# A change to a kernel

A Trainium2 kernel in Tile. Each change is traced through the code before it is run; then its result is given, and at the end why.

## The inputs

From the reference program:

~~~python
D_MODEL = 1024
BATCH = 1
SEQ = 256
DEPTH = 1
HEAD_DIM = 64
N_HEADS_A = D_MODEL // (2 * HEAD_DIM)
N_HEADS_B = D_MODEL // (2 * HEAD_DIM)
WIDTH_A = N_HEADS_A * HEAD_DIM
WIDTH_B = N_HEADS_B * HEAD_DIM
MIX_WIDTH = WIDTH_A + WIDTH_B
N_IDX_HEADS = 8
IDX_DIM = 64
TOPK_MAX = 256
D_FF = 2816
N_BUCKETS = 32
MAX_DISTANCE = 128
SPARSE_BLOCK = 32
SB_BLOCK = 128
N_SUBLAYERS = 3
N_MOD = 3 * N_SUBLAYERS
EPS = 1e-6
IN_SIZES = [WIDTH_A, WIDTH_A, WIDTH_A, N_IDX_HEADS * IDX_DIM, IDX_DIM, N_IDX_HEADS,
            WIDTH_B, WIDTH_B, WIDTH_B]
IN_COLS = sum(IN_SIZES)
IN_SPLITS = list(np.cumsum(IN_SIZES)[:-1])
FOURIER_GROUPS = 4
FOURIER_WIDTH = D_MODEL // 2
FOURIER_GROUP_DIM = FOURIER_WIDTH // FOURIER_GROUPS
MLA_HEADS = 8
QK_NOPE_DIM = 64
QK_ROPE_DIM = 32
V_HEAD_DIM = (D_MODEL // 2) // MLA_HEADS
Q_LORA_RANK = 384
KV_LORA_RANK = 256
Q_BLOCK = 128
ROPE_THETA = 10000.0
NORM_EPS = 1e-6
N_ADA = 9
SPLIT_1 = FOURIER_WIDTH
SPLIT_2 = SPLIT_1 + Q_LORA_RANK
def setup_inputs(seed=0):
    out = dict(first_inputs(seed))
    for name, value in second_inputs(seed + 1).items():
        if name != "x":
            out[name + "_2"] = value
    return out
def setup_inputs(seed=0):
    import zlib
    import numpy as np
    out = dict(_drawn_inputs(seed))
    spreads = {}
    factors = {'g_out_a': 5.218,
     'g_out_b': 5.179,
     'ada_b_2': 4.914,
     'ffn1_norm_2': 8.0,
     'mix_norm_2': 8.0,
     'q_norm_2': 8.0,
     'w_q_up_2': 8.0,
     'kv_norm_2': 8.0,
     'w_kv_up_2': 3.713,
     'w_mla_out_2': 3.765,
     'ffn2_norm_2': 55.033,
     'final_norm_2': 8.753}
    for name, (base, spread) in spreads.items():
        noise = np.random.default_rng([zlib.crc32(name.encode()), seed]).standard_normal(out[name].shape)
        drawn = base * np.exp(spread * noise) if base else spread * noise
        out[name] = __import__('jax').numpy.asarray(drawn.astype(out[name].dtype))
    for name, factor in factors.items():
        out[name] = (out[name] * factor).astype(out[name].dtype)
    return out
~~~

## The kernel

This version passes the check below. Parts that the changes do not touch are left out, as marked.

~~~python
import math
from contextlib import ExitStack
import numpy as np
import concourse.bass as bass
import concourse.bass_isa as bass_isa
import concourse.tile as tile
from concourse import mybir
from concourse._compat import with_exitstack
F32 = mybir.dt.float32
F32R = mybir.dt.float32r
I32 = mybir.dt.int32
AF = mybir.ActivationFunctionType
OP = mybir.AluOpType
AX = mybir.AxisListType
D = 1024
S = 256
DFF = 2816
NB = DFF // 256
EPS = 1e-6
BIG = 1.0e30
LOW = -3.0e38
TAKEN = -3.3e38
PIECES = 10
RAWS = 3
class Piece:
    def __init__(self, chunk, lo, n):
        self.chunk, self.lo, self.n = chunk, lo, n
        self.left = chunk.users
        self.h = self.l = None
class Chunk:
    def __init__(self, srcs, a, n, per, users):
        self.srcs, self.a, self.n, self.users = srcs, a, n, users
        self.raw = None
        self.pieces = [Piece(self, i, min(per, a - i)) for i in range(0, a, per)]
        self.steps = len(self.pieces)
class AdaChunk:
    def __init__(self, src, vec, k0):
        self.srcs, self.a, self.n = [(src, 0, 1024)], 2, 1024
        self.vec, self.k0 = vec, k0
        self.raw = None
        self.steps = 2
class Vec:
    def __init__(self, blk, col, kind, g=None, factor=1.0, first=False):
        self.blk, self.col, self.kind, self.g, self.factor, self.first = blk, col, kind, g, factor, first
        self.acc = None
        self.nxt = None
        self.ready = False
@with_exitstack
def body(ctx: ExitStack, tc: tile.TileContext, I, K, out, upto=99):
    nc = tc.nc
    PE, ACT, DVE, POOL = nc.tensor, nc.scalar, nc.vector, nc.gpsimd
    cnt = [0]
    def T(pool, shape, dt, tag):
        cnt[0] += 1
        return pool.tile(shape, dt, tag=tag, name=f"{tag}_{cnt[0]}")
    const = ctx.enter_context(tc.tile_pool(name="const", bufs=1))
    rawp = ctx.enter_context(tc.tile_pool(name="rawp", bufs=RAWS))
    wp = ctx.enter_context(tc.tile_pool(name="wp", bufs=PIECES))
    accp = ctx.enter_context(tc.tile_pool(name="accp", bufs=2))
    modp = ctx.enter_context(tc.tile_pool(name="modp", bufs=1))
    nrm = ctx.enter_context(tc.tile_pool(name="nrm", bufs=2))
    ps = ctx.enter_context(tc.tile_pool(name="ps", bufs=2, space=bass.MemoryType.PSUM))
    dram = ctx.enter_context(tc.tile_pool(name="dram", bufs=1, space=bass.MemoryType.DRAM))
    def bank(tag):
        cnt[0] += 1
        return ps.tile([128, 512], F32, tag=tag, name=f"{tag}_{cnt[0]}", bufs=4 if tag == "acc" else 2)
    ctx.enter_context(tc.manual_schedule())
    h = const.tile([128, 2, D], F32, name="h")
    nTh = const.tile([128, 2, 8, 128], F32R, name="nTh")
    nTl = const.tile([128, 2, 8, 128], F32R, name="nTl")
    ident = const.tile([128, 128], F32, name="ident")
    mhalf = const.tile([128, 1], F32, name="mhalf")
    cvec = const.tile([128, 2, 8], F32, name="cvec")
    cosb = const.tile([128, 2, 16], F32, name="cosb")
    sinb = const.tile([128, 2, 16], F32, name="sinb")
    def rows(ap, k0, a, c0, n):
        return ap[k0 * 128:(k0 + a) * 128, c0:c0 + n].rearrange("(k p) c -> p k c", p=128)
    W = {}
    def gu_chunks(key, b, g, u):
        cs = [Chunk([(rows(g, k0, 4, b * 256, 256), 0, 256), (rows(u, k0, 4, b * 256, 256), 256, 256)],
                    4, 512, 2, 2) for k0 in (0, 4)]
        W[key, "gu", b] = [p for c in cs for p in c.pieces]
        return cs
    def mat_chunks(key, ap, kt, c0, n, users, k00=0):
        step = max(1, 2048 // n)
        per = max(1, 1024 // n)
        cs = []
        for k0 in range(0, kt, step):
            a = min(step, kt - k0)
            cs.append(Chunk([(rows(ap, k00 + k0, a, c0, n), 0, n)], a, n, per, users))
        W[key] = [p for c in cs for p in c.pieces]
        return cs
    def ffn_chunks(key, g, u, d):
        dcs = [mat_chunks((key, "d", b), d[b * 256:(b + 1) * 256], 2, 0, 1024, 2) for b in range(NB)]
        gcs = [gu_chunks(key, b, g, u) for b in range(NB)]
        order = gcs[0] + gcs[1] + dcs[0] + dcs[1]
        for b in range(2, NB):
            order += gcs[b] + dcs[b]
        return order
    ada = (I["w_ada"], I["ada_w_2"])
    adb = (I["b_ada"], I["ada_b_2"])
    gpre = [I["g_pre"][i:i + 1] for i in range(3)] + [I["ffn1_norm_2"], I["mix_norm_2"], I["ffn2_norm_2"]]
    gpost = [I["g_post"][i:i + 1] for i in range(3)]
    gfac = [16.0, 32.0, 16.0, 0.5, 0.5, 0.5]
    vecs = {}
    for p in range(6):
        blk, i = divmod(p, 3)
        vecs["S", p] = Vec(blk, 3 * i, "S", first=p == 0)
        vecs["A", p] = Vec(blk, 3 * i + 1, "A", gpre[p], first=p == 0)
        vecs["G", p] = Vec(blk, 3 * i + 2, "G", gpost[i] if blk == 0 else None, gfac[p])
    vorder = [("S", 0), ("A", 0)]
    phase_vecs = []
    for p in range(6):
        v = [("G", p)] + ([("S", p + 1), ("A", p + 1)] if p < 5 else [])
        phase_vecs.append(v)
        vorder += v
    for a, b in zip(vorder, vorder[1:]):
        vecs[a].nxt = vecs[b]
    def ada_chunks(v):
        return [AdaChunk(rows(ada[v.blk], 2 * j, 2, v.col * 1024, 1024), v, 2 * j) for j in range(4)]
    w1, w2 = I["w_in"], I["w_in_2"]
    phase_w = []
    phase_w.append(ffn_chunks("f0", I["w_ffn_gate"][0], I["w_ffn_up"][0], I["w_ffn_down"][0]))
    phase_w.append(
        mat_chunks("va", w1, 8, 1024, 512, 2) + mat_chunks("vb", w1, 8, 3144, 512, 2)
# ... lines 126 to 132 left out
    phase_w.append(
# ... lines 134 to 139 left out
        + mat_chunks("wm", I["w_mla_out_2"], 4, 0, 1024, 2)
        + mat_chunks("wo2", I["w_out_2"], 8, 0, 1024, 2))
    phase_w.append(ffn_chunks("f3", I["ffn2_w_gate_2"], I["ffn2_w_up_2"], I["ffn2_w_down_2"]))
    def spread(ws, as_):
        out, done = [], 0
        for i, c in enumerate(ws):
            out.append(c)
            want = min(len(as_), (i + 1) * len(as_) * 16 // (15 * len(ws)))
            while done < want:
                out.append(as_[done])
                done += 1
        return out
    loads = ada_chunks(vecs["S", 0]) + ada_chunks(vecs["A", 0])
    for p in range(min(6, upto)):
        loads += spread(phase_w[p], [c for v in phase_vecs[p] for c in ada_chunks(vecs[v])])
    items = []
    hold = []
    for c in loads:
        steps = [(c, i) for i in range(c.steps)]
        if isinstance(c, AdaChunk) and not c.vec.first:
            items.append(steps[0])
            hold.append(steps[1])
        else:
            for s in steps:
                items.append(s)
                if hold:
                    items.append(hold.pop(0))
    items += hold
    st = {"load": 0, "item": 0, "live": 0, "raw": 0}
    def load_more():
        while st["load"] < len(loads) and st["raw"] < RAWS:
            c = loads[st["load"]]
            c.raw = T(rawp, [128, 2048], F32, "raw")
            v = c.raw[:, :c.a * c.n].rearrange("p (a n) -> p a n", n=c.n)
            for src, o, n in c.srcs:
                nc.sync.dma_start(v[:, :, o:o + n], src)
            c.view = v
            c.todo = c.steps
            st["load"] += 1
            st["raw"] += 1
# ... lines 180 to 184 left out
    jobs = []
    calm = [False]
    def vec_init(v):
        settle()
        v.acc = T(accp, [128, 1024], F32, "acc")
        POOL.memset(v.acc, 0.0)
        nc.sync.dma_start(v.acc[0:1, :], adb[v.blk][:, v.col * 1024:(v.col + 1) * 1024])
    mod = {}
    def vec_finish(v):
        def reduce(q):
            if q == 0:
                v.m = mod[v.kind] = T(modp, [128, 1024], F32, "mod" + v.kind)
            cs = slice(q * 256, (q + 1) * 256)
            POOL.partition_all_reduce(v.m[:, cs], v.acc[:, cs], 128, bass_isa.ReduceOp.add)
            if q == 3 and v.g is not None:
                nc.sync.dma_start(v.acc, v.g.partition_broadcast(128))
        def scale(q):
            m = v.m[:, q * 256:(q + 1) * 256]
            if v.kind == "A":
                POOL.tensor_scalar(m, m, 1.0, 32.0, op0=OP.add, op1=OP.mult)
            else:
                POOL.tensor_scalar(m, m, v.factor, 1.0, op0=OP.mult, op1=OP.mult)
            if v.g is not None:
                POOL.tensor_tensor(m, m, v.acc[:, q * 256:(q + 1) * 256], op=OP.mult)
        v.ready = True
        for q in range(4):
            jobs.append(lambda q=q: reduce(q))
        if v.kind != "S":
            for q in range(4):
                jobs.append(lambda q=q: scale(q))
    def settle(n=99):
        while n > 0 and jobs:
            jobs.pop(0)()
            n -= 1
    def step():
        c, i = items[st["item"]]
        if isinstance(c, AdaChunk):
            v, k = c.vec, c.k0 + i
            DVE.scalar_tensor_tensor(v.acc, c.view[:, i, :], cvec[:, v.blk, k:k + 1], v.acc,
                                     op0=OP.mult, op1=OP.add)
            if k == 4 and v.nxt is not None and v.nxt.acc is None:
                vec_init(v.nxt)
            if k == 7 and not v.first:
                vec_finish(v)
            r = 0
        else:
            p = c.pieces[i]
            sz = p.n * c.n
            src = c.view[:, p.lo:p.lo + p.n, :]
            hi = T(wp, [128, 1024], F32R, "wh")[:, :sz].rearrange("p (a n) -> p a n", n=c.n)
            lo = T(wp, [128, 1024], F32R, "wl")[:, :sz].rearrange("p (a n) -> p a n", n=c.n)
            ACT.activation(hi, src, AF.Copy)
            DVE.tensor_tensor(lo, src, hi.bitcast(F32), op=OP.subtract)
            p.h, p.l = hi, lo
            st["live"] += 1
            r = 1
        st["item"] += 1
        finished(c)
        return r
    def blocked():
        if st["item"] >= len(items):
            return True
        c, i = items[st["item"]]
        return not isinstance(c, AdaChunk) and st["live"] >= PIECES
    def tick(n=1):
        while n > 0 and not blocked():
            n -= step()
        if calm[0]:
            settle(1)
    phase = [0]
    def close():
        calm[0] = False
        for v in phase_vecs[phase[0]]:
            while not vecs[v].ready:
                assert not blocked(), "modulation waits for room"
                step()
        settle()
        phase[0] += 1
    def need(p):
        while p.h is None:
            assert not blocked(), "weights wait for room"
            step()
    def done(p):
        p.left -= 1
        if p.left == 0:
            st["live"] -= 1
    def mm3(o, ah, al, bh, bl, first, last):
        PE.matmul(o, ah, bh, start=first, stop=False)
        PE.matmul(o, al, bh, start=False, stop=False)
        PE.matmul(o, ah, bl, start=False, stop=last)
    def run(gen, n):
        for _ in range(n):
            if next(gen, "end") == "end":
                return False
        return True
    def drain(gen):
        for _ in gen:
            pass
    def rstd_of(ssum, add):
        v = T(nrm, [128, 1], F32, "ms")
        r = T(nrm, [128, 1], F32, "rs")
        DVE.tensor_scalar(v, ssum[:, 0:1], ssum[:, 1:2], add, op0=OP.add, op1=OP.add)
        POOL.tensor_tensor(r, v, mhalf, op=OP.pow)
        return r
    def squares(src, ssum, c, n=512):
        cnt[0] += 1
        junk = nrm.tile([128, 512], F32, tag="junk", name=f"junk_{cnt[0]}", bufs=1)
        ACT.activation(junk[:, :n], src, AF.Square, accum_out=ssum[:, c:c + 1])
# ... lines 293 to 298 left out
    def update(t, accs, post):
        G = mod["G"]
        if post:
            ssum = T(nrm, [128, 2], F32, "ss")
            for c in range(2):
                squares(accs[c], ssum, c)
            r = rstd_of(ssum, 1024 * EPS)
            yield
        s2 = T(nrm, [128, 2], F32, "ss")
        for c in range(2):
            cs = slice(c * 512, (c + 1) * 512)
            u = T(nrm, [128, 512], F32, "u")
            if post:
                DVE.scalar_tensor_tensor(u, accs[c], r, G[:, cs], op0=OP.mult, op1=OP.mult)
            else:
                DVE.tensor_tensor(u, accs[c], G[:, cs], op=OP.mult)
            DVE.tensor_tensor(h[:, t, cs], h[:, t, cs], u, op=OP.add)
            squares(h[:, t, cs], s2, c)
        yield
        rst[t] = rstd_of(s2, 1024 * EPS)
        yield
    def modulated(t):
        r = rst[t]
        pts = {}
        for q in range(5):
            if q < 4:
                cs = slice(q * 256, (q + 1) * 256)
                xq = T(nrm, [128, 256], F32, "xq")
                DVE.scalar_tensor_tensor(xq, h[:, t, cs], r, mod["A"][:, cs], op0=OP.mult, op1=OP.mult)
                DVE.tensor_tensor(xq, xq, mod["S"][:, cs], op=OP.add)
                pts[q] = bank("tr")
                for i in range(2):
                    PE.transpose(pts[q][:, i * 128:(i + 1) * 128], xq[:, i * 128:(i + 1) * 128], ident)
            if q > 0:
                split_T(nTh[:, t, 2 * q - 2:2 * q, :], nTl[:, t, 2 * q - 2:2 * q, :], pts.pop(q - 1), 256)
    def split_T(hi, lo, pt, n):
        src = pt[:, :n].rearrange("p (a b) -> p a b", b=128)
        ACT.activation(hi, src, AF.Copy)
        DVE.tensor_tensor(lo, src, hi.bitcast(F32), op=OP.subtract)
    def ffn(key, post, opening):
        with tc.tile_pool(name=key, bufs=2) as fp:
            acc = {}
            gus, hts = {}, {}
            def gu(t, b, j0, j1, tk=True):
                if j0 == 0:
                    gus[t, b] = bank("gu")
                o = gus[t, b]
                for j in range(j0, j1):
                    p = W[key, "gu", b][j]
                    need(p)
                    for kk in range(2):
                        k = 2 * j + kk
                        mm3(o, nTh[:, t, k, :], nTl[:, t, k, :], p.h[:, kk, :], p.l[:, kk, :], k == 0, k == 7)
                    done(p)
                if j1 == 4:
                    sg = T(fp, [128, 256], F32, "sg")
                    ACT.activation(sg, o[:, 0:256], AF.Silu)
                    hh = T(fp, [128, 256], F32, f"hh{t}")
                    DVE.tensor_tensor(hh, sg, o[:, 256:512], op=OP.mult)
                    hts[t, b] = hh
                if tk:
                    tick()
            def tr(t, b):
                hh = hts[t, b]
                pt = bank("tr")
                for i in range(2):
                    PE.transpose(pt[:, i * 128:(i + 1) * 128], hh[:, i * 128:(i + 1) * 128], ident)
                cnt[0] += 1
                hi = fp.tile([128, 2, 128], F32R, tag=f"hth{t}", name=f"hth{cnt[0]}", bufs=3)
                lo = fp.tile([128, 2, 128], F32R, tag=f"htl{t}", name=f"htl{cnt[0]}", bufs=3)
                split_T(hi, lo, pt, 256)
                hts[t, b] = hi, lo
            def dn(t, b, tk=True):
                if b == 0:
                    acc[t] = [bank("acc"), bank("acc")]
                hi, lo = hts.pop((t, b))
                for kk in range(2):
                    p = W[key, "d", b][kk]
                    need(p)
                    for c in range(2):
                        cs = slice(c * 512, (c + 1) * 512)
                        mm3(acc[t][c], hi[:, kk, :], lo[:, kk, :], p.h[:, 0, cs], p.l[:, 0, cs],
                            b == 0 and kk == 0, b == NB - 1 and kk == 1)
                    done(p)
                if tk:
                    tick()
            gu(0, 0, 0, 2), gu(0, 0, 2, 4), gu(0, 1, 0, 2), tr(0, 0), gu(0, 1, 2, 4)
            opening()
            dn(0, 0), gu(1, 0, 0, 2), tr(0, 1), gu(1, 0, 2, 4), dn(0, 1)
            gu(1, 1, 0, 2), tr(1, 0), gu(1, 1, 2, 4), dn(1, 0)
            for b in range(2, NB - 1):
                calm[0] = b < NB - 2
                gu(0, b, 0, 2), tr(1, b - 1), gu(0, b, 2, 4)
                if b - 1 < NB - 3:
                    dn(1, b - 1)
                gu(1, b, 0, 2), tr(0, b), gu(1, b, 2, 4), dn(0, b)
            b = NB - 1
            close()
            gu(0, b, 0, 2), tr(1, b - 1), gu(0, b, 2, 4)
            gu(1, b, 0, 2), tr(0, b), gu(1, b, 2, 3), dn(0, b)
            fin0 = update(0, acc[0], post)
            run(fin0, 1)
            gu(1, b, 3, 4)
            run(fin0, 1)
            dn(1, b - 2)
            run(fin0, 1)
            tr(1, b), dn(1, b - 1), dn(1, b)
            drain(fin0)
            return acc[1]
    for t in range(2):
        ACT.dma_start(h[:, t, :], I["x"][t * 128:(t + 1) * 128, :])
    craw = const.tile([128, 2, 8], F32, name="craw")
    for i, nme in enumerate(("c", "c_2")):
        ACT.dma_start(craw[:, i, :], I[nme].rearrange("o (k p) -> p (o k)", p=128))
    ACT.activation(cvec, craw, AF.Silu)
    POOL.memset(ident, 0.0)
    POOL.affine_select(out=ident, in_=ident, compare_op=OP.not_equal, fill=1.0, base=0,
                       pattern=[[-1, 128]], channel_multiplier=1)
    POOL.memset(mhalf, -0.5)
    vec_init(vecs["S", 0])
    vec_init(vecs["A", 0])
    load_more()
    with tc.tile_pool(name="start", bufs=1) as sp:
        gB = T(sp, [128, 1024], F32, "gB")
        POOL.dma_start(gB, vecs["A", 0].g.partition_broadcast(128))
        POOL.tensor_scalar(gB, gB, 32.0, 1.0, op0=OP.mult, op1=OP.mult)
        ones = T(sp, [128, 128], F32, "ones")
        POOL.memset(ones, 1.0)
        posi = T(sp, [128, 2], I32, "posi")
        POOL.dma_start(posi, I["positions_2"].rearrange("o (t p) -> p (o t)", p=128))
        invf = T(sp, [128, 16], F32, "invf")
# ... lines 430 to 438 left out
        kk = T(sp, [128, 2, 2, 16], F32, "kk")
# ... lines 440 to 442 left out
        DVE.tensor_scalar(kk, kk, rnd, None, op0=OP.add)
        DVE.tensor_scalar(kk, kk, rnd, None, op0=OP.subtract)
# ... lines 445 to 448 left out
        for cc in (c1, c2, c3):
# ... lines 450 to 453 left out
        ACT.activation(sinb, ang[:, 0], AF.Sin)
        ACT.activation(cosb, ang[:, 1], AF.Sin)
        def first_mod(v):
            m = T(modp, [128, 1024], F32, "mod" + v.kind)
            for c in range(2):
                cs = slice(c * 512, (c + 1) * 512)
                p = bank("acc")
                PE.matmul(p, ones, v.acc[:, cs], start=True, stop=True)
                if v.kind == "S":
                    ACT.activation(m[:, cs], p, AF.Copy)
                else:
                    DVE.scalar_tensor_tensor(m[:, cs], p, 1.0, gB[:, cs], op0=OP.add, op1=OP.mult)
            mod[v.kind] = m
        for _ in range(8):
            step()
        first_mod(vecs["S", 0])
        for _ in range(8):
            step()
        first_mod(vecs["A", 0])
        modulated(0)
    def between(acc, post):
        modulated(0)
        fin1 = update(1, acc, post)
        drain(fin1)
        return lambda: modulated(1)
    def leave():
        for t in range(2):
            nc.sync.dma_start(out[t * 128:(t + 1) * 128, :], h[:, t, :])
    acc = ffn("f0", True, lambda: modulated(1))
    if upto == 1:
        drain(update(1, acc, True))
        leave()
        return
    opening = between(acc, True)
    def unit(t, key, n, o):
        k = 0
        for p in W[key]:
            need(p)
            for kk in range(p.n):
                mm3(o, nTh[:, t, k, :], nTl[:, t, k, :], p.h[:, kk, :], p.l[:, kk, :], k == 0, k == 7)
                k += 1
                if k % 4 == 0 and n > 256:
                    tick()
            done(p)
        tick()
    def stationary(key, dst, scale):
        for ct in range(4):
            if ct % 2 == 0:
# ... lines 502 to 518 left out
            yield
    def out_part(t, accs, key, oh, ol, first, last):
        n = len(W[key])
        for k, p in enumerate(W[key]):
            need(p)
            for c in range(2):
                cs = slice(c * 512, (c + 1) * 512)
                mm3(accs[c], oh(t, k), ol(t, k), p.h[:, 0, cs], p.l[:, 0, cs], first and k == 0, last and k == n - 1)
            done(p)
            if k % 2:
                tick()
            yield
    def mix1(opening):
        with tc.tile_pool(name="m4", bufs=8) as m4, tc.tile_pool(name="m1", bufs=1) as m1, \
                tc.tile_pool(name="m2", bufs=4) as m2:
            big = lambda shape, dt=F32: T(m4, shape, dt, "m4")
# ... lines 535 to 564 left out
            wi = T(m1, [128, 2, 8], F32, "wi")
            def proj_v(t, key, dst):
                o = bank("gu")
                unit(t, key, 512, o)
                ACT.activation(dst[:, t, :], o, AF.Copy)
            def proj_ki(t):
                o = bank("gu")
                unit(t, "kiwi", 72, o[:, :72])
                ssum = T(nrm, [128, 2], F32, "ss")
                squares(o[:, 0:64], ssum, 0, 64)
                v = T(nrm, [128, 1], F32, "ms")
                r = T(nrm, [128, 1], F32, "rs")
                DVE.tensor_scalar(v, ssum[:, 0:1], 1.0 / 64, EPS, op0=OP.mult, op1=OP.add)
                POOL.tensor_tensor(r, v, mhalf, op=OP.pow)
                kin = tmp(128)
                for i in range(2):
                    DVE.scalar_tensor_tensor(kin[:, i * 64:(i + 1) * 64], o[:, 0:64], r, gk, op0=OP.mult, op1=OP.mult)
                DVE.tensor_scalar(wi[:, t, :], o[:, 64:72], float(512 ** -0.5), None, op0=OP.mult)
                return kin
            def ki_T(t, kin):
                pt = bank("tr")
                PE.transpose(pt[:, :128], kin, ident)
                ACT.activation(kiT[:, t * 128:(t + 1) * 128], pt[:, :128], AF.Copy)
            proj_v(0, "va", va), proj_v(0, "vb", vb)
            kin0 = proj_ki(0)
            opening()
            proj_v(1, "va", va), proj_v(1, "vb", vb)
            kin1 = proj_ki(1)
            calm[0] = True
# ... lines 594 to 602 left out
            bdr = dram.tile([8, 128, 384], F32, name="bdr")
# ... lines 604 to 646 left out
            def sb_z(g):
# ... lines 648 to 658 left out
                L = tmp(768)
# ... lines 660 to 711 left out
            for i, nme in enumerate(("g_out_a", "g_out_b")):
                nc.sync.dma_start(gob[:, i, :], I[nme].partition_broadcast(128))
            def head_norm(t, o, gi, k0):
                ssum = T(nrm, [128, 2], F32, "ss")
                squares(o[:, t, :], ssum, 0)
# ... lines 717 to 807 left out
            while run(p1, 1):
                run(fin0, 1)
            drain(fin0)
            drain(out_part(1, acc1, "woa", lambda t, k: nTh[:, t, k, :], lambda t, k: nTl[:, t, k, :], False, True))
            return acc1
    acc = mix1(opening)
    if upto == 2:
        drain(update(1, acc, True))
        leave()
        return
    opening = between(acc, True)
    acc = ffn("f1", True, opening)
    if upto == 3:
        drain(update(1, acc, True))
        leave()
        return
    opening = between(acc, True)
    acc = ffn("f2", False, opening)
    if upto == 4:
        drain(update(1, acc, False))
        leave()
        return
    opening = between(acc, False)
    def mix2(opening):
        with tc.tile_pool(name="x4", bufs=11) as x4, tc.tile_pool(name="x1", bufs=1) as x1p, \
                tc.tile_pool(name="x2", bufs=3) as x2:
            big = lambda shape, dt=F32: T(x4, shape, dt, "x4")
# ... lines 835 to 838 left out
            U = big([128, 2, 512])
# ... lines 840 to 845 left out
            lat, qs, ks = {}, {}, {}
            def rope(dst, src, t, heads):
                c = cosb[:, t, :].unsqueeze(1).to_broadcast([128, heads, 16])
                s = sinb[:, t, :].unsqueeze(1).to_broadcast([128, heads, 16])
                x1, x2_ = src[:, :, 0:16], src[:, :, 16:32]
                a = tmp(heads * 32).rearrange("p (a b) -> p a b", b=32)
                DVE.tensor_tensor(a[:, :, 0:16], x2_, s, op=OP.mult)
                DVE.tensor_tensor(a[:, :, 16:32], x1, s, op=OP.mult)
                DVE.tensor_tensor(dst[:, :, 0:16], x1, c, op=OP.mult)
                DVE.tensor_tensor(dst[:, :, 16:32], x2_, c, op=OP.mult)
                DVE.tensor_tensor(dst[:, :, 0:16], dst[:, :, 0:16], a[:, :, 0:16], op=OP.subtract)
                DVE.tensor_tensor(dst[:, :, 16:32], dst[:, :, 16:32], a[:, :, 16:32], op=OP.add)
            def latents(t):
                o = bank("gu")
                unit(t, "z1a", 512, o)
                o2 = bank("gu")
                unit(t, "z1b", 160, o2[:, :160])
                ssum = T(nrm, [128, 4], F32, "ss4")
                squares(o[:, 0:384], ssum, 0, 384)
                squares(o[:, 384:512], ssum, 1, 128)
                squares(o2[:, 0:128], ssum, 2, 128)
                ms = T(nrm, [128, 2], F32, "ms2")
                r = T(nrm, [128, 2], F32, "rs2")
                DVE.tensor_scalar(ms[:, 0:1], ssum[:, 0:1], 1.0 / 384, EPS, op0=OP.mult, op1=OP.add)
                DVE.tensor_tensor(ms[:, 1:2], ssum[:, 1:2], ssum[:, 2:3], op=OP.add)
                DVE.tensor_scalar(ms[:, 1:2], ms[:, 1:2], 1.0 / 256, EPS, op0=OP.mult, op1=OP.add)
                for i in range(2):
                    POOL.tensor_tensor(r[:, i:i + 1], ms[:, i:i + 1], mhalf, op=OP.pow)
                l = big([128, 640])
                DVE.scalar_tensor_tensor(l[:, 0:384], o[:, 0:384], r[:, 0:1], gl[:, 0:384], op0=OP.mult, op1=OP.mult)
                DVE.scalar_tensor_tensor(l[:, 384:512], o[:, 384:512], r[:, 1:2], gl[:, 384:512], op0=OP.mult, op1=OP.mult)
                DVE.scalar_tensor_tensor(l[:, 512:640], o2[:, 0:128], r[:, 1:2], gl[:, 512:640], op0=OP.mult, op1=OP.mult)
                rope(kr[:, t:t + 1, :], o2[:, 128:160].unsqueeze(1), t, 1)
                lat[t] = l
            def four_in(t):
                o = bank("gu")
                unit(t, "uf", 512, o)
                ACT.activation(U[:, t, :], o, AF.Copy)
# ... lines 884 to 896 left out
            def up(t):
# ... lines 898 to 922 left out
                rope(qr, qs[t][:, :, 64:96], t, 8)
                DVE.tensor_copy(qs[t][:, :, 64:96], qr)
                tick()
            latents(0)
            four_in(0)
            opening()
            latents(1)
            calm[0] = True
            four_in(1)
# ... lines 932 to 960 left out
            up(1)
            def gates(nme):
                for c in range(2):
                    for t in range(2):
# ... lines 965 to 981 left out
            kT = [big([96, 4, 256]) for _ in range(2)]
            def head_T(src, dst, t):
                for c in range(2):
                    pt = bank("tr")
# ... lines 986 to 1092 left out
            fin0 = update(0, accs[0], False)
            accs[1] = [bank("acc"), bank("acc")]
            o1 = out_part(1, accs[1], "wo2", lambda t, k: nTh[:, t, k, :], lambda t, k: nTl[:, t, k, :], True, True)
            while run(o1, 1):
                run(fin0, 1)
            drain(fin0)
            return accs[1]
    acc = mix2(opening)
    if upto == 5:
        drain(update(1, acc, False))
        leave()
        return
    opening = between(acc, False)
    def last_opening():
        opening()
        mod["F"] = T(modp, [128, 1024], F32, "modA")
        nc.sync.dma_start(mod["F"], I["final_norm_2"].partition_broadcast(128))
        POOL.tensor_scalar(mod["F"], mod["F"], 32.0, 1.0, op0=OP.mult, op1=OP.mult)
    acc = ffn("f3", False, last_opening)
    def final(t):
        for c in range(2):
            cs = slice(c * 512, (c + 1) * 512)
            u = T(nrm, [128, 512], F32, "u")
            DVE.scalar_tensor_tensor(u, h[:, t, cs], rst[t], mod["F"][:, cs], op0=OP.mult, op1=OP.mult)
            nc.sync.dma_start(out[t * 128:(t + 1) * 128, cs], u)
# ... lines 1118 to 1120 left out
NAMES = ["x", "c", "w_ada", "b_ada", "g_pre", "g_post", "w_ffn_gate", "w_ffn_up", "w_ffn_down", "w_in", "g_kidx",
# ... lines 1122 to 1125 left out
DROP = {"x", "w_ada", "g_pre", "g_post", "w_ffn_gate", "w_ffn_up", "w_ffn_down", "w_in", "w_out", "ada_w_2",
# ... lines 1127 to 1131 left out
    cs = np.concatenate([np.cos(th), np.sin(th)], axis=1).astype(np.float32)
# ... lines 1133 to 1144 left out
def kernel(upto=99, **inputs):
# ... lines 1146 to 1148 left out
    arrays, I, K = {}, {}, {}
    for n in NAMES:
        a = np.ascontiguousarray(inputs[n])
        arrays["in_" + n] = a
        ap = nc.dram_tensor("in_" + n, a.shape, mybir.dt.from_np(a.dtype), kind="ExternalInput").ap()
# ... lines 1154 to 1157 left out
        I[n] = ap
    for n, a in tables().items():
        arrays[n] = np.ascontiguousarray(a)
        K[n] = nc.dram_tensor(n, a.shape, F32, kind="ExternalInput").ap()
    o = nc.dram_tensor("out", (1, S, D), F32, kind="ExternalOutput").ap()
# ... lines 1163 to 1167 left out
~~~

## The check

Each version is built for the chip and then run in the instruction-level simulator with its race detector on. The run must end, and the outputs must be finite and agree with the reference within bounds. A version can fail by a data race, a semaphore race, a deadlock, NaN or inf, wrong values, a read of memory that it has not written, or a refusal by the build. The simulator fills memory that was never written with NaN and refuses most reads of bytes that still belong to an earlier tile. Tile gives a tile its slot at its first write; tiles of one tag take their slots in the order in which the code first writes them, while other ready work may be reordered; a deadlock over slots is found when the kernel is built.

## Change 1, to the kernel above

~~~diff
--- before.py
+++ after.py
@@ -21,7 +21,7 @@
 LOW = -3.0e38
 TAKEN = -3.3e38
 PIECES = 10
-RAWS = 3
+RAWS = 6
 class Piece:
     def __init__(self, chunk, lo, n):
         self.chunk, self.lo, self.n = chunk, lo, n
@@ -35,10 +35,10 @@
         self.steps = len(self.pieces)
 class AdaChunk:
     def __init__(self, src, vec, k0):
-        self.srcs, self.a, self.n = [(src, 0, 1024)], 2, 1024
+        self.srcs, self.a, self.n = [(src, 0, 1024)], 1, 1024
         self.vec, self.k0 = vec, k0
         self.raw = None
-        self.steps = 2
+        self.steps = 1
 class Vec:
     def __init__(self, blk, col, kind, g=None, factor=1.0, first=False):
         self.blk, self.col, self.kind, self.g, self.factor, self.first = blk, col, kind, g, factor, first
@@ -71,18 +71,19 @@
     ident = const.tile([128, 128], F32, name="ident")
     mhalf = const.tile([128, 1], F32, name="mhalf")
     cvec = const.tile([128, 2, 8], F32, name="cvec")
+    gcol = const.tile([128, 6, 8], F32, name="gcol")
     cosb = const.tile([128, 2, 16], F32, name="cosb")
     sinb = const.tile([128, 2, 16], F32, name="sinb")
     def rows(ap, k0, a, c0, n):
         return ap[k0 * 128:(k0 + a) * 128, c0:c0 + n].rearrange("(k p) c -> p k c", p=128)
     W = {}
     def gu_chunks(key, b, g, u):
-        cs = [Chunk([(rows(g, k0, 4, b * 256, 256), 0, 256), (rows(u, k0, 4, b * 256, 256), 256, 256)],
-                    4, 512, 2, 2) for k0 in (0, 4)]
+        cs = [Chunk([(rows(g, k0, 2, b * 256, 256), 0, 256), (rows(u, k0, 2, b * 256, 256), 256, 256)],
+                    2, 512, 2, 2) for k0 in (0, 2, 4, 6)]
         W[key, "gu", b] = [p for c in cs for p in c.pieces]
         return cs
     def mat_chunks(key, ap, kt, c0, n, users, k00=0):
-        step = max(1, 2048 // n)
+        step = max(1, 1024 // n)
         per = max(1, 1024 // n)
         cs = []
         for k0 in range(0, kt, step):
@@ -106,7 +107,7 @@
     for p in range(6):
         blk, i = divmod(p, 3)
         vecs["S", p] = Vec(blk, 3 * i, "S", first=p == 0)
-        vecs["A", p] = Vec(blk, 3 * i + 1, "A", gpre[p], first=p == 0)
+        vecs["A", p] = Vec(blk, 3 * i + 1, "A", p, first=p == 0)
         vecs["G", p] = Vec(blk, 3 * i + 2, "G", gpost[i] if blk == 0 else None, gfac[p])
     vorder = [("S", 0), ("A", 0)]
     phase_vecs = []
@@ -117,7 +118,7 @@
     for a, b in zip(vorder, vorder[1:]):
         vecs[a].nxt = vecs[b]
     def ada_chunks(v):
-        return [AdaChunk(rows(ada[v.blk], 2 * j, 2, v.col * 1024, 1024), v, 2 * j) for j in range(4)]
+        return [AdaChunk(rows(ada[v.blk], k, 1, v.col * 1024, 1024), v, k) for k in range(8)]
     w1, w2 = I["w_in"], I["w_in_2"]
     phase_w = []
     phase_w.append(ffn_chunks("f0", I["w_ffn_gate"][0], I["w_ffn_up"][0], I["w_ffn_down"][0]))
@@ -140,36 +141,24 @@
         + mat_chunks("wm", I["w_mla_out_2"], 4, 0, 1024, 2)
         + mat_chunks("wo2", I["w_out_2"], 8, 0, 1024, 2))
     phase_w.append(ffn_chunks("f3", I["ffn2_w_gate_2"], I["ffn2_w_up_2"], I["ffn2_w_down_2"]))
-    def spread(ws, as_):
+    def spread(ws, as_, by, start):
         out, done = [], 0
         for i, c in enumerate(ws):
             out.append(c)
-            want = min(len(as_), (i + 1) * len(as_) * 16 // (15 * len(ws)))
+            want = max(0, min(len(as_), int(((i + 1) / len(ws) - start) / (by - start) * len(as_))))
             while done < want:
                 out.append(as_[done])
                 done += 1
         return out
     loads = ada_chunks(vecs["S", 0]) + ada_chunks(vecs["A", 0])
     for p in range(min(6, upto)):
-        loads += spread(phase_w[p], [c for v in phase_vecs[p] for c in ada_chunks(vecs[v])])
-    items = []
-    hold = []
-    for c in loads:
-        steps = [(c, i) for i in range(c.steps)]
-        if isinstance(c, AdaChunk) and not c.vec.first:
-            items.append(steps[0])
-            hold.append(steps[1])
-        else:
-            for s in steps:
-                items.append(s)
-                if hold:
-                    items.append(hold.pop(0))
-    items += hold
+        loads += spread(phase_w[p], [c for v in phase_vecs[p] for c in ada_chunks(vecs[v])], *((0.7, 0.0) if p in (1, 4) else (0.85, 0.08)))
+    items = [(c, i) for c in loads for i in range(c.steps)]
     st = {"load": 0, "item": 0, "live": 0, "raw": 0}
     def load_more():
         while st["load"] < len(loads) and st["raw"] < RAWS:
             c = loads[st["load"]]
-            c.raw = T(rawp, [128, 2048], F32, "raw")
+            c.raw = T(rawp, [128, 1024], F32, "raw")
             v = c.raw[:, :c.a * c.n].rearrange("p (a n) -> p a n", n=c.n)
             for src, o, n in c.srcs:
                 nc.sync.dma_start(v[:, :, o:o + n], src)
@@ -193,25 +182,32 @@
     def vec_finish(v):
         def reduce(q):
             if q == 0:
-                v.m = mod[v.kind] = T(modp, [128, 1024], F32, "mod" + v.kind)
+                v.m = T(modp, [128, 1024], F32, "modG" if v.kind == "G" else "modT")
             cs = slice(q * 256, (q + 1) * 256)
             POOL.partition_all_reduce(v.m[:, cs], v.acc[:, cs], 128, bass_isa.ReduceOp.add)
-            if q == 3 and v.g is not None:
-                nc.sync.dma_start(v.acc, v.g.partition_broadcast(128))
+            if q == 3 and v.kind == "G":
+                mod["G"] = v.m
+                if v.g is not None:
+                    nc.sync.dma_start(v.acc, v.g.partition_broadcast(128))
         def scale(q):
             m = v.m[:, q * 256:(q + 1) * 256]
-            if v.kind == "A":
-                POOL.tensor_scalar(m, m, 1.0, 32.0, op0=OP.add, op1=OP.mult)
-            else:
-                POOL.tensor_scalar(m, m, v.factor, 1.0, op0=OP.mult, op1=OP.mult)
+            POOL.tensor_scalar(m, m, v.factor, 1.0, op0=OP.mult, op1=OP.mult)
             if v.g is not None:
                 POOL.tensor_tensor(m, m, v.acc[:, q * 256:(q + 1) * 256], op=OP.mult)
+        def column():
+            c = T(modp, [128, 8], F32, "col" + v.kind)
+            nc.sync.dma_start(c, v.m[0:1, :].rearrange("o (k p) -> p (o k)", p=128))
+            mod[v.kind] = c
+            if v.kind == "A":
+                DVE.scalar_tensor_tensor(c, c, 1.0, gcol[:, v.g, :], op0=OP.add, op1=OP.mult)
         v.ready = True
         for q in range(4):
             jobs.append(lambda q=q: reduce(q))
-        if v.kind != "S":
+        if v.kind == "G":
             for q in range(4):
                 jobs.append(lambda q=q: scale(q))
+        else:
+            jobs.append(column)
     def settle(n=99):
         while n > 0 and jobs:
             jobs.pop(0)()
@@ -320,22 +316,35 @@
     def modulated(t):
         r = rst[t]
         pts = {}
-        for q in range(5):
-            if q < 4:
-                cs = slice(q * 256, (q + 1) * 256)
-                xq = T(nrm, [128, 256], F32, "xq")
-                DVE.scalar_tensor_tensor(xq, h[:, t, cs], r, mod["A"][:, cs], op0=OP.mult, op1=OP.mult)
-                DVE.tensor_tensor(xq, xq, mod["S"][:, cs], op=OP.add)
-                pts[q] = bank("tr")
-                for i in range(2):
-                    PE.transpose(pts[q][:, i * 128:(i + 1) * 128], xq[:, i * 128:(i + 1) * 128], ident)
-            if q > 0:
-                split_T(nTh[:, t, 2 * q - 2:2 * q, :], nTl[:, t, 2 * q - 2:2 * q, :], pts.pop(q - 1), 256)
+        for q in range(4):
+            xq = T(nrm, [128, 256], F32, "xq")
+            hq = h[:, t, q * 256:(q + 1) * 256]
+            if t == 0:
+                DVE.tensor_scalar(xq, hq, r, None, op0=OP.mult)
+            else:
+                ACT.activation(xq, hq, AF.Copy, scale=r)
+            pts[q] = bank("tr" if q < 2 else "acc")
+            for i in range(2):
+                PE.transpose(pts[q][:, i * 128:(i + 1) * 128], xq[:, i * 128:(i + 1) * 128], ident)
+            if q == 1:
+                yield
+        for q in range(4):
+            affine(t, q, pts[q])
+    def affine(t, q, src):
+        n = T(nrm, [128, 256], F32, "nq")
+        for i in range(2):
+            k = 2 * q + i
+            ACT.activation(n[:, i * 128:(i + 1) * 128], src[:, i * 128:(i + 1) * 128], AF.Identity,
+                           scale=mod["A"][:, k:k + 1], bias=mod["S"][:, k:k + 1])
+        hi, lo = nTh[:, t, 2 * q:2 * q + 2, :], nTl[:, t, 2 * q:2 * q + 2, :]
+        n3 = n.rearrange("p (a b) -> p a b", b=128)
+        DVE.tensor_copy(hi, n3)
+        DVE.tensor_tensor(lo, n3, hi.bitcast(F32), op=OP.subtract)
     def split_T(hi, lo, pt, n):
         src = pt[:, :n].rearrange("p (a b) -> p a b", b=128)
         ACT.activation(hi, src, AF.Copy)
         DVE.tensor_tensor(lo, src, hi.bitcast(F32), op=OP.subtract)
-    def ffn(key, post, opening):
+    def ffn(key, post, late, ahead=lambda: modulated(0)):
         with tc.tile_pool(name=key, bufs=2) as fp:
             acc = {}
             gus, hts = {}, {}
@@ -353,11 +362,15 @@
                 if j1 == 4:
                     sg = T(fp, [128, 256], F32, "sg")
                     ACT.activation(sg, o[:, 0:256], AF.Silu)
-                    hh = T(fp, [128, 256], F32, f"hh{t}")
-                    DVE.tensor_tensor(hh, sg, o[:, 256:512], op=OP.mult)
-                    hts[t, b] = hh
+                    hts[t, b] = sg
+                    if t == 0 or b < NB - 1:
+                        up1(b, t)
                 if tk:
                     tick()
+            def up1(b, t=1):
+                hh = T(fp, [128, 256], F32, f"hh{t}")
+                DVE.tensor_tensor(hh, hts[t, b], gus[t, b][:, 256:512], op=OP.mult)
+                hts[t, b] = hh
             def tr(t, b):
                 hh = hts[t, b]
                 pt = bank("tr")
@@ -368,11 +381,11 @@
                 lo = fp.tile([128, 2, 128], F32R, tag=f"htl{t}", name=f"htl{cnt[0]}", bufs=3)
                 split_T(hi, lo, pt, 256)
                 hts[t, b] = hi, lo
-            def dn(t, b, tk=True):
+            def dn(t, b, tk=True, part=(0, 2)):
                 if b == 0:
                     acc[t] = [bank("acc"), bank("acc")]
-                hi, lo = hts.pop((t, b))
-                for kk in range(2):
+                hi, lo = hts[t, b]
+                for kk in range(*part):
                     p = W[key, "d", b][kk]
                     need(p)
                     for c in range(2):
@@ -382,9 +395,16 @@
                     done(p)
                 if tk:
                     tick()
-            gu(0, 0, 0, 2), gu(0, 0, 2, 4), gu(0, 1, 0, 2), tr(0, 0), gu(0, 1, 2, 4)
-            opening()
-            dn(0, 0), gu(1, 0, 0, 2), tr(0, 1), gu(1, 0, 2, 4), dn(0, 1)
+            run(late, 1)
+            gu(0, 0, 0, 2), gu(0, 0, 2, 4)
+            tick(1)
+            run(late, 1)
+            gu(0, 1, 0, 2), tr(0, 0), gu(0, 1, 2, 4)
+            tick(1)
+            run(late, 1)
+            dn(0, 0)
+            drain(late)
+            gu(1, 0, 0, 2), tr(0, 1), gu(1, 0, 2, 4), dn(0, 1)
             gu(1, 1, 0, 2), tr(1, 0), gu(1, 1, 2, 4), dn(1, 0)
             for b in range(2, NB - 1):
                 calm[0] = b < NB - 2
@@ -395,34 +415,46 @@
             b = NB - 1
             close()
             gu(0, b, 0, 2), tr(1, b - 1), gu(0, b, 2, 4)
-            gu(1, b, 0, 2), tr(0, b), gu(1, b, 2, 3), dn(0, b)
+            gu(1, b, 0, 2), tr(0, b), gu(1, b, 2, 3), dn(0, b, False)
             fin0 = update(0, acc[0], post)
             run(fin0, 1)
-            gu(1, b, 3, 4)
-            run(fin0, 1)
-            dn(1, b - 2)
-            run(fin0, 1)
-            tr(1, b), dn(1, b - 1), dn(1, b)
+            gu(1, b, 3, 4, False)
             drain(fin0)
+            up1(b)
+            dn(1, b - 2, False), dn(1, b - 1, False, (0, 1))
+            tr(1, b)
+            dn(1, b - 1, False, (1, 2))
+            if ahead is not None:
+                m0 = ahead()
+                run(m0, 1)
+                dn(1, b, False, (0, 1))
+                drain(m0)
+                tick(2)
+                dn(1, b, False, (1, 2))
+                tick(1)
+            else:
+                dn(1, b, False)
             return acc[1]
     for t in range(2):
         ACT.dma_start(h[:, t, :], I["x"][t * 128:(t + 1) * 128, :])
-    craw = const.tile([128, 2, 8], F32, name="craw")
-    for i, nme in enumerate(("c", "c_2")):
-        ACT.dma_start(craw[:, i, :], I[nme].rearrange("o (k p) -> p (o k)", p=128))
-    ACT.activation(cvec, craw, AF.Silu)
     POOL.memset(ident, 0.0)
     POOL.affine_select(out=ident, in_=ident, compare_op=OP.not_equal, fill=1.0, base=0,
                        pattern=[[-1, 128]], channel_multiplier=1)
     POOL.memset(mhalf, -0.5)
+    rows_in = T(nrm, [64, 128], F32, "xq")
+    for i, nme in enumerate(("c", "c_2")):
+        ACT.dma_start(rows_in[i * 8:i * 8 + 8, :], I[nme].rearrange("o (k p) -> (o k) p", p=128))
+    for p in range(6):
+        ACT.dma_start(rows_in[16 + p * 8:24 + p * 8, :], gpre[p].rearrange("o (k p) -> (o k) p", p=128))
+    pt = bank("tr")
+    PE.transpose(pt[:, :64], rows_in, ident[:64, :64])
+    ACT.activation(cvec, pt[:, 0:16].rearrange("p (a b) -> p a b", b=8), AF.Silu)
+    DVE.tensor_scalar(gcol, pt[:, 16:64].rearrange("p (a b) -> p a b", b=8), 32.0, None, op0=OP.mult)
     vec_init(vecs["S", 0])
     vec_init(vecs["A", 0])
     load_more()
     with tc.tile_pool(name="start", bufs=1) as sp:
-        gB = T(sp, [128, 1024], F32, "gB")
-        POOL.dma_start(gB, vecs["A", 0].g.partition_broadcast(128))
-        POOL.tensor_scalar(gB, gB, 32.0, 1.0, op0=OP.mult, op1=OP.mult)
-        ones = T(sp, [128, 128], F32, "ones")
+        ones = T(sp, [128, 1], F32, "ones")
         POOL.memset(ones, 1.0)
         posi = T(sp, [128, 2], I32, "posi")
         POOL.dma_start(posi, I["positions_2"].rearrange("o (t p) -> p (o t)", p=128))
@@ -454,15 +486,14 @@
         ACT.activation(sinb, ang[:, 0], AF.Sin)
         ACT.activation(cosb, ang[:, 1], AF.Sin)
         def first_mod(v):
-            m = T(modp, [128, 1024], F32, "mod" + v.kind)
-            for c in range(2):
-                cs = slice(c * 512, (c + 1) * 512)
-                p = bank("acc")
-                PE.matmul(p, ones, v.acc[:, cs], start=True, stop=True)
-                if v.kind == "S":
-                    ACT.activation(m[:, cs], p, AF.Copy)
-                else:
-                    DVE.scalar_tensor_tensor(m[:, cs], p, 1.0, gB[:, cs], op0=OP.add, op1=OP.mult)
+            m = T(modp, [128, 8], F32, "col" + v.kind)
+            p = bank("acc")
+            for k in range(8):
+                PE.matmul(p[:, k:k + 1], v.acc[:, k * 128:(k + 1) * 128], ones, start=True, stop=True)
+            if v.kind == "S":
+                ACT.activation(m, p[:, 0:8], AF.Copy)
+            else:
+                DVE.scalar_tensor_tensor(m, p[:, 0:8], 1.0, gcol[:, 0, :], op0=OP.add, op1=OP.mult)
             mod[v.kind] = m
         for _ in range(8):
             step()
@@ -470,21 +501,24 @@
         for _ in range(8):
             step()
         first_mod(vecs["A", 0])
-        modulated(0)
+        drain(modulated(0))
     def between(acc, post):
-        modulated(0)
-        fin1 = update(1, acc, post)
-        drain(fin1)
-        return lambda: modulated(1)
+        yield from update(1, acc, post)
+        yield from modulated(1)
+    def first():
+        yield
+        yield
+        yield
+        yield from modulated(1)
     def leave():
         for t in range(2):
             nc.sync.dma_start(out[t * 128:(t + 1) * 128, :], h[:, t, :])
-    acc = ffn("f0", True, lambda: modulated(1))
+    acc = ffn("f0", True, first())
     if upto == 1:
         drain(update(1, acc, True))
         leave()
         return
-    opening = between(acc, True)
+    late = between(acc, True)
     def unit(t, key, n, o):
         k = 0
         for p in W[key]:
@@ -528,7 +562,7 @@
             if k % 2:
                 tick()
             yield
-    def mix1(opening):
+    def mix1(late):
         with tc.tile_pool(name="m4", bufs=8) as m4, tc.tile_pool(name="m1", bufs=1) as m1, \
                 tc.tile_pool(name="m2", bufs=4) as m2:
             big = lambda shape, dt=F32: T(m4, shape, dt, "m4")
@@ -585,9 +619,12 @@
                 pt = bank("tr")
                 PE.transpose(pt[:, :128], kin, ident)
                 ACT.activation(kiT[:, t * 128:(t + 1) * 128], pt[:, :128], AF.Copy)
-            proj_v(0, "va", va), proj_v(0, "vb", vb)
+            run(late, 1)
+            proj_v(0, "va", va)
+            run(late, 1)
+            proj_v(0, "vb", vb)
+            drain(late)
             kin0 = proj_ki(0)
-            opening()
             proj_v(1, "va", va), proj_v(1, "vb", vb)
             kin1 = proj_ki(1)
             calm[0] = True
@@ -808,27 +845,33 @@
             while run(p1, 1):
                 run(fin0, 1)
             drain(fin0)
-            drain(out_part(1, acc1, "woa", lambda t, k: nTh[:, t, k, :], lambda t, k: nTl[:, t, k, :], False, True))
+            p1 = out_part(1, acc1, "woa", lambda t, k: nTh[:, t, k, :], lambda t, k: nTl[:, t, k, :], False, True)
+            run(p1, 2)
+            m0 = modulated(0)
+            run(m0, 1)
+            run(p1, 1)
+            drain(m0)
+            drain(p1)
             return acc1
-    acc = mix1(opening)
+    acc = mix1(late)
     if upto == 2:
         drain(update(1, acc, True))
         leave()
         return
-    opening = between(acc, True)
-    acc = ffn("f1", True, opening)
+    late = between(acc, True)
+    acc = ffn("f1", True, late)
     if upto == 3:
         drain(update(1, acc, True))
         leave()
         return
-    opening = between(acc, True)
-    acc = ffn("f2", False, opening)
+    late = between(acc, True)
+    acc = ffn("f2", False, late)
     if upto == 4:
         drain(update(1, acc, False))
         leave()
         return
-    opening = between(acc, False)
-    def mix2(opening):
+    late = between(acc, False)
+    def mix2(late):
         with tc.tile_pool(name="x4", bufs=11) as x4, tc.tile_pool(name="x1", bufs=1) as x1p, \
                 tc.tile_pool(name="x2", bufs=3) as x2:
             big = lambda shape, dt=F32: T(x4, shape, dt, "x4")
@@ -923,9 +966,11 @@
                 rope(qr, qs[t][:, :, 64:96], t, 8)
                 DVE.tensor_copy(qs[t][:, :, 64:96], qr)
                 tick()
+            run(late, 1)
             latents(0)
+            run(late, 1)
             four_in(0)
-            opening()
+            drain(late)
             latents(1)
             calm[0] = True
             four_in(1)
@@ -1093,22 +1138,27 @@
             fin0 = update(0, accs[0], False)
             accs[1] = [bank("acc"), bank("acc")]
             o1 = out_part(1, accs[1], "wo2", lambda t, k: nTh[:, t, k, :], lambda t, k: nTl[:, t, k, :], True, True)
-            while run(o1, 1):
+            for k in range(5):
+                run(o1, 1)
                 run(fin0, 1)
-            drain(fin0)
+            m0 = modulated(0)
+            run(m0, 1)
+            run(o1, 1)
+            drain(m0)
+            drain(o1)
             return accs[1]
-    acc = mix2(opening)
+    acc = mix2(late)
     if upto == 5:
         drain(update(1, acc, False))
         leave()
         return
-    opening = between(acc, False)
+    late = between(acc, False)
     def last_opening():
-        opening()
-        mod["F"] = T(modp, [128, 1024], F32, "modA")
+        yield from late
+        mod["F"] = T(modp, [128, 1024], F32, "modT")
         nc.sync.dma_start(mod["F"], I["final_norm_2"].partition_broadcast(128))
         POOL.tensor_scalar(mod["F"], mod["F"], 32.0, 1.0, op0=OP.mult, op1=OP.mult)
-    acc = ffn("f3", False, last_opening)
+    acc = ffn("f3", False, last_opening(), None)
     def final(t):
         for c in range(2):
             cs = slice(c * 512, (c + 1) * 512)
~~~

### Trace

1. The hunks in order:
   - RAWS goes from 3 to 6. AdaChunk carries one k block, with `steps` 1.
   - `gcol` [128,6,8] is added. Gate/up chunks become four of a=2, and `mat_chunks` uses step 1024//n.
   - A vectors carry the index p as `g`. `ada_chunks` gives 8 chunks. `spread` takes `by` and `start`, and `items` becomes a plain list. `raw` shrinks to [128,1024].
   - `vec_finish` uses tags modG, modT, colS and colA, with a `column` job that reads an SBUF row by DMA.
   - `modulated` becomes a generator with tr and acc banks. `affine` uses tag nq.
   - `ffn` takes `late` and `ahead`, and gains `up1` and `part` in `dn`.
   - The start loads `rows_in` and transposes it. `first_mod` makes columns.
   - `between`, `first` and `last_opening` become generators, and mix1 and mix2 take `late`. modT also holds F.

2. Does each chunk fit its raw tile? gu: 2·512 = 1024. n=1024: 1·1024. n=512: 2·512. n=160: step 6, 960 and then 320. n=72: step 14, a=8, 576. All fit. Pieces keep their old sizes and order (gu has four, each d has two), so `W[key,"gu",b][j]` for j 0..3 and `W[key,"d",b][kk]` stay valid. Raw space is 6·4 KiB against 3·8 KiB, which is equal.

3. Do the ada steps still cover k 0..7? `k = c.k0 + i` with k0 0..7 and i=0 gives each k once. k==4 starts the next vector and k==7 finishes this one. The start runs 8 steps for S0, `first_mod`, 8 for A0, `first_mod`. G0's acc is taken at A0's k==4, after S0's acc was read by its matmuls. The two accp slots suffice.

4. Can a new G, S or A replace one that `late` still reads? In an ffn, G jobs run at the earliest when S reaches k==4, the 13th ada chunk. With start 0.08 and by 0.85 over 66 weights that is near weight 33, while `late` is drained after d0, the tenth weight. For phases 1 and 4 the 13th chunk falls at 0.38 of the list. Live pieces are capped at 10 until t=1 frees some, and update(1) has finished its reads of G by the second `run(late, 1)` in mix1 and the first in mix2. The S column job waits for A's k==4 (the 21st), `calm` or `close`, all after `drain(late)` on these counts; the full weight lists are partly left out, but the order holds unless a mix list had about 16 chunks or fewer. The printed keys of mix2 alone pass that: z1a 4, z1b 2, uf 4, wm 4 and wo2 8.

5. Does `close` meet a full piece set? Ada chunks end after weight 57 of 66. By b=10, dn(0,9) has forced weight 60, so every vector is ready and `close` only settles. At the start gu0, gu1 and d0 make 8 + 2 = 10 live, and the check before the last is 9 < 10. At b=10 the live pieces are d8, d9, what remains of gu10, d10 and any pieces of the next phase that `tick` has reached, within 10.

6. Is the generator order right? With post, `update` yields three times, so three runs finish it and `drain(late)` does modulated(1) before gu(1,0). Without post, the third run stops inside modulated(1) holding two tr banks; only dn(0,0), which takes acc banks, intervenes. `first()` uses three empty yields. In each case nTh[:,1] is written before its first reader.

7. Do four acc banks suffice? At an ffn's end acc[1] holds two, and acc[0]'s two are freed because `drain(fin0)` precedes `ahead()`. modulated(0) takes those two. Next, dn(0,0) takes two after affine has read them, and old acc[1] has been read by update(1). modulated(1) then takes that pair, and dn(1,0) a freed pair. The mix tails also finish fin0 before `modulated(0)`: five runs against two yields in mix2. No cycle arises.

8. `up1` is deferred only for t=1, b=10. `gu` stores sg, no gu bank is taken before `up1(b)`, and tr(1,b) follows. `dn` no longer pops, so the halves (0,1) and (1,2) read the same hi and lo. Three hth slots hold b=8, 9 and 10. The start flag is at b=0, kk=0 and the stop flag at b=10, kk=1.

9. Are the start values right? rows_in is rows 0-7 c, 8-15 c_2, then 16+8p: all 64 rows are written before the transpose. Output [128,64] with a 64×64 identity matches. cvec[:,i,k] is column 8i+k, and gcol is 32·g. ident is filled before. The gpre entries need two dims; g_pre slices have them, and the axis handling in `kernel` is left out.

10. Does `first_mod` lose columns by eight start=True matmuls in one bank? Output column k is the sum over partitions of acc[:,128k+m]. The Trainium skill's PSUM page says `first_mm` clears bits, not data, and nothing accumulates afterwards. Columns 0..7 keep their values.

11. Is the arithmetic of `modulated` unchanged? xq = h·r, transposed, then Identity with scale A[:,k] and bias S[:,k]: n = h·r·32(1+a)g + s on the transposed feature axis. The skill's ScalarE page allows [128,1] scale and bias pointers. hi is DVE-written as F32R and lo = n − hi, so the pair still sums to n. Each nq half is written before the reads.

12. Is `nc.sync.dma_start(c, v.m[0:1, :].rearrange("o (k p) -> p (o k)", p=128))` legal? The source is one partition's row; the view gives dims of step 1 count 128 and step 128 count 8, offsets 0..1023, all inside partition 0. The destination has 128 partitions of 8. The skill's DMA page warns about later dims that step partitions; here none does. It also says neuron-cc refuses a plain transposed SBUF form, and whether this one-partition view counts is not stated. By element addresses the values are right: c[p,k] = m[0,128k+p]. The residual risk is a build refusal or a mis-read leading dim.

13. The modT slot: S's m is read by its column DMA before A's reduce is issued, and F comes after A5's column. Each is ordered by Tile's release.

14. Weighing: slots, banks, counts and values close. The riskiest new access is the column DMA in step 12, closed only by its offsets staying in one row, with a legality doubt. The forecast is a pass, with build refusal the main alternative.

Verdict before the run: it passes the check (chance of passing: 66 in 100).

### Result

The version was refused by the build.

~~~text
ValueError: I-1358: neuron-cc cannot compile the DMA traced at kernel.py:199. Its source access pattern on modT_277_1249 is [[1, 128], [128, 8], [1, 1]] ([step, count] in elements, after Bass reshaped it to match the other side), starting at element 0. Dim 0 has a step of 1, but dim 0 on SB visits partitions, which are 1024 elements apart in this tensor. To stay inside one partition, make that partition dim 0 with a count of 1 and put the steps in later dims, for example tile[p : p + 1, :].rearrange("o (a b) -> o a b", b=...). To visit several partitions, step a multiple of 1024 elements, or issue one DMA for each step of dim 0.
  line 1215, in kernel: r = _run(nc, [arrays], core_ids=[0])
~~~

## Trying a fix

The message names the DMA in `column`, which change 1 added: `nc.sync.dma_start(c, v.m[0:1, :].rearrange("o (k p) -> p (o k)", p=128))`. Its source starts with `[1, 128]`. The rearrange puts `p` first, so dim 0 steps one element, while a partition of modT is 1024 elements away. Step 12 counted offsets 0 to 1023 inside partition 0, but on SBUF dim 0 alone visits partitions. A repair that keeps the copy by DMA must turn the row into 128 partitions of 8 with a legal access on each side. Through a DRAM tile, the first DMA reads a plain row, and the second uses the view that `craw` used on `I[nme]`. The other printed uses of that view read DRAM inputs, so only this line needs mending.

~~~diff
--- before.py
+++ after.py
@@ -197,5 +197,7 @@
         def column():
             c = T(modp, [128, 8], F32, "col" + v.kind)
-            nc.sync.dma_start(c, v.m[0:1, :].rearrange("o (k p) -> p (o k)", p=128))
+            row = T(dram, [1, 1024], F32, "row" + v.kind)
+            nc.sync.dma_start(row[0:1, :], v.m[0:1, :])
+            nc.sync.dma_start(c, row[0:1, :].rearrange("o (k p) -> p (o k)", p=128))
             mod[v.kind] = c
             if v.kind == "A":
~~~

The SBUF source becomes one partition of 1024 contiguous elements, and the strided view moves to DRAM, where no dim means partitions. The values stay c[p,k] = m[0,128k+p]. Tile orders the second DMA after the first through the DRAM tile, as it must for `bdr`. The new cost is, for each column job, a 4 KiB DRAM tile and one more DMA and wait in the sync queue. The main risk is a second fault of change 1 behind the refusal, such as a slot wait or a left-out line. Chance of passing: 77 in 100.

The patched version passed the check.

The run confirms that the patched version builds and that its outputs agree with the reference; it was not run on a chip. The patch cures the fault and keeps the column layout; it gives up the direct SBUF-to-SBUF copy for a pass through DRAM. That Tile orders the DRAM tile "as it must for `bdr`" was a guess at left-out lines: only the allocation of `bdr` is printed.

## Why change 1 failed

On the SBUF side of a DMA dim 0 alone visits partitions, so a step there of less than a partition row that spreads one partition's row over several is refused; as the message puts it for this pattern, the step is to be a whole number of partition rows, or the count 1 with the steps in later dims. Offsets that all lie in one partition do not make another pattern legal. The rule in this form comes from the message. The Trainium skill's DMA page agrees that the DGE takes the partition from dim 0 only, and says that neuron-cc rejects the plain transposed form.

Before the change no such access was needed here: `partition_all_reduce` left the sums on all 128 partitions, and `modulated` read `mod["A"][:, cs]` and `mod["S"][:, cs]` as rows. Where the kernel wanted columns, for `craw`, it rearranged a DRAM input, which has no partition dim.

On a chip. The build refuses this version, so no program exists and nothing reaches a chip.

The trace in hindsight. Step 12 reached the right line and closed it wrongly. It wrote "The skill's DMA page warns about later dims that step partitions; here none does". That sentence is true of the later dims, but the fault is in dim 0, which walks elements where partitions are expected. The trace took legality to follow from the addresses. Writing out `rearrange("o (k p) -> p (o k)", p=128)` on a tile of shape [128, 1024], dim 0 first, shows the fault before the run.

The step even recalled that neuron-cc refuses a plain transposed SBUF form, but left that as a doubt. Step 14 repeated the mistake by ranking the access as closed by its offsets, though it did name build refusal as the main alternative.

The deciding counts in steps 2 and 5 hold: the chunks fit their raw tiles, the ada chunks end after weight 57 of 66, and ten pieces are live at the start. The patched version leaves these counts as they were and passed. Step 4 has a slip that does not change the outcome: in an ffn G's jobs need not wait for S's k==4, because `calm` is set from b=2 on, after `drain(late)`, and each `tick` then pops one job once G's k==7 has queued them.

To carry over. When a change adds a DMA that rearranges an SBUF tile, write out the access pattern and compare dim 0's step with the tile's row length; a row spread over partitions puts a step of less than a row there (here 1), which the build refuses even if every offset lies in one partition.
